# Token-major V through vector block transposes and a DRAM round trip; reordered tail output stores and gain multiplies

A Trainium2 kernel in Tile, reviewed for correctness before it was run.

## The reference

~~~python
import math
import jax, jax.numpy as jnp
from jax import lax
import numpy as np
D_MODEL = 1024
BATCH = 1
SEQ = 512
DEPTH = 1
DEC_BATCH = 8
DEC_SEQ = 4
PAST_LEN = 4096
PAGE_SIZE = 128
D_RNN = D_MODEL
N_LRU_BLOCKS = 8
LRU_BLOCK = D_RNN // N_LRU_BLOCKS
CONV_LRU = 4
LRU_C = 8.0
N_HEADS = 8
N_KV = 2
HEAD_DIM = D_MODEL // N_HEADS
WINDOW = 128
N_BUCKETS = 32
MAX_EXACT = N_BUCKETS // 2
MAX_DISTANCE = 128
D_FF = 4 * D_MODEL
CONV_FF = 3
EPS = 1e-6
Q_COLS = N_HEADS * HEAD_DIM
KV_COLS = N_KV * HEAD_DIM
IN_COLS = D_RNN + Q_COLS + 2 * KV_COLS + 2 * D_MODEL
kernel_name = "hawk_swa_sink_convffn_step"
def _rmsnorm(x, g):
    x32 = x.astype(jnp.float32)
    y = x32 * lax.rsqrt(jnp.mean(x32 * x32, axis=-1, keepdims=True) + EPS) * g.astype(jnp.float32)
    return y.astype(x.dtype)
def _causal_dwconv(x, prev, w, b):
    width = w.shape[0]
    xx = jnp.concatenate([prev.astype(x.dtype), x], axis=1)
    y = lax.conv_general_dilated(xx, w[:, None, :].astype(x.dtype), window_strides=(1,), padding='VALID',
                                 dimension_numbers=('NWC', 'WIO', 'NWC'), feature_group_count=x.shape[-1])
    return y + b.astype(x.dtype), xx[:, -(width - 1):]
def _rg_lru(x, h0, wr, br, wi, bi, lam, pos0):
    B, T, _ = x.shape
    x32 = x.astype(jnp.float32)
    xb = x32.reshape(B, T, N_LRU_BLOCKS, LRU_BLOCK)
    r = jax.nn.sigmoid(jnp.einsum('btnc,ncd->btnd', xb, wr.astype(jnp.float32)).reshape(B, T, D_RNN) + br.astype(jnp.float32))
    i = jax.nn.sigmoid(jnp.einsum('btnc,ncd->btnd', xb, wi.astype(jnp.float32)).reshape(B, T, D_RNN) + bi.astype(jnp.float32))
    log_a = -LRU_C * r * jax.nn.softplus(-lam.astype(jnp.float32))
    a = jnp.exp(log_a)
    mult = jnp.sqrt(jnp.maximum(-jnp.expm1(2.0 * log_a), 0.0))
    pos = pos0 + jnp.arange(T)
    mult = jnp.where((pos == 0)[None, :, None], 1.0, mult)
    bterm = mult * (i * x32)
    bterm = jnp.concatenate([bterm[:, :1] + a[:, :1] * h0.astype(jnp.float32)[:, None], bterm[:, 1:]], axis=1)
    def combine(left, right):
        a1, b1 = left
        a2, b2 = right
        return a1 * a2, a2 * b1 + b2
    _, h = lax.associative_scan(combine, (a, bterm), axis=1)
    return h.astype(x.dtype), h[:, -1]
def _t5_bucket(d):
    n = jnp.maximum(d, 0)
    nf = jnp.maximum(n, 1).astype(jnp.float32)
    large = MAX_EXACT + (jnp.log(nf / MAX_EXACT) / math.log(MAX_DISTANCE / MAX_EXACT)
                         * (N_BUCKETS - MAX_EXACT)).astype(jnp.int32)
    large = jnp.minimum(large, N_BUCKETS - 1)
    return jnp.where(n < MAX_EXACT, n, large)
def _band_attention(qb, kb, vb, d, valid, sink, rel_bias):
    B, N, Tq, H, HD = qb.shape
    Tk = kb.shape[2]
    G = H // N_KV
    qg = qb.reshape(B, N, Tq, N_KV, G, HD)
    s = jnp.einsum('bnqkgd,bnskd->bnkgqs', qg, kb).astype(jnp.float32) * (HD ** -0.5)
    bias = rel_bias.astype(jnp.float32)[_t5_bucket(d)]
    bias = jnp.transpose(bias, (2, 0, 1)).reshape(N_KV, G, Tq, Tk)
    s = jnp.where(valid[None, :, None, None], s + bias, -jnp.inf)
    sk = sink.astype(jnp.float32).reshape(1, 1, N_KV, G, 1, 1)
    m = jnp.maximum(jnp.max(s, axis=-1, keepdims=True), sk)
    p = jnp.exp(s - m)
    p = p / (jnp.sum(p, axis=-1, keepdims=True) + jnp.exp(sk - m))
    o = jnp.einsum('bnkgqs,bnskd->bnqkgd', p.astype(vb.dtype), vb)
    return o.reshape(B, N * Tq, H * HD)
def _mixer(h, lru_h0, lru_conv_prev, k_cache, v_cache, pos0, w_in, conv_w, conv_b, wr, br, wi, bi, lam,
           w_lru_o, w_attn_o, w_out, sink, rel_bias):
    B, T, _ = h.shape
    proj = h @ w_in
    c0 = D_RNN
    c1 = c0 + Q_COLS
    c2 = c1 + KV_COLS
    c3 = c2 + KV_COLS
    xr, q, k, v, g = jnp.split(proj, [c0, c1, c2, c3], axis=-1)
    g_lru, g_attn = jnp.split(g, 2, axis=-1)
    xc, conv_state = _causal_dwconv(xr, lru_conv_prev, conv_w, conv_b)
    lru_out, h_last = _rg_lru(xc, lru_h0, wr, br, wi, bi, lam, pos0)
    q = q.reshape(B, T, N_HEADS, HEAD_DIM)
    k = k.reshape(B, T, N_KV, HEAD_DIM)
    v = v.reshape(B, T, N_KV, HEAD_DIM)
    if k_cache is None:
        nb = T // WINDOW
        qb = q.reshape(B, nb, WINDOW, N_HEADS, HEAD_DIM)
        def blocks(z):
            zpad = jnp.concatenate([jnp.zeros((B, WINDOW) + z.shape[2:], z.dtype), z], axis=1)
            prev = zpad[:, :T].reshape(B, nb, WINDOW, N_KV, HEAD_DIM)
            cur = z.reshape(B, nb, WINDOW, N_KV, HEAD_DIM)
            return jnp.concatenate([prev, cur], axis=2)
        kb, vb = blocks(k), blocks(v)
        d = (jnp.arange(WINDOW)[:, None] + WINDOW) - jnp.arange(2 * WINDOW)[None, :]
        in_band = (d >= 0) & (d < WINDOW)
        key_exists = (jnp.arange(nb)[:, None, None] > 0) | (jnp.arange(2 * WINDOW)[None, None, :] >= WINDOW)
        valid = in_band[None] & key_exists
        attn = _band_attention(qb, kb, vb, d, valid, sink, rel_bias)
        k_state, v_state = k[:, -WINDOW:], v[:, -WINDOW:]
    else:
        kk = jnp.concatenate([k_cache.astype(k.dtype), k], axis=1)
        vv = jnp.concatenate([v_cache.astype(v.dtype), v], axis=1)
        d = (jnp.arange(T)[:, None] + WINDOW) - jnp.arange(WINDOW + T)[None, :]
        valid = ((d >= 0) & (d < WINDOW))[None]
        attn = _band_attention(q[:, None], kk[:, None], vv[:, None], d, valid, sink, rel_bias)
        k_state, v_state = kk[:, -WINDOW:], vv[:, -WINDOW:]
    merged = jax.nn.sigmoid(g_lru) * (lru_out @ w_lru_o) + jax.nn.sigmoid(g_attn) * (attn @ w_attn_o)
    return merged @ w_out, h_last, conv_state, k_state, v_state
def _conv_ffn(h, prev, w_up, conv_w, conv_b, w_down):
    u = h @ w_up
    u, conv_state = _causal_dwconv(u, prev, conv_w, conv_b)
    val, gate = jnp.split(u, 2, axis=-1)
    return (jax.nn.gelu(gate, approximate=True) * val) @ w_down, conv_state
def _layer(x, lru_h0, lru_conv_prev, k_cache, v_cache, ffn_prev, pos0, l,
           norm_mix_pre, norm_mix_post, norm_ffn_pre, norm_ffn_post, w_in, conv_lru_w, conv_lru_b,
           lru_wr, lru_br, lru_wi, lru_bi, lru_lambda, w_lru_o, w_attn_o, w_out, attn_sink, rel_bias,
           w_up, ffn_conv_w, ffn_conv_b, w_down):
    m, h_last, conv_state, k_state, v_state = _mixer(
        _rmsnorm(x, norm_mix_pre[l]), lru_h0, lru_conv_prev, k_cache, v_cache, pos0,
        w_in[l], conv_lru_w[l], conv_lru_b[l], lru_wr[l], lru_br[l], lru_wi[l], lru_bi[l], lru_lambda[l],
        w_lru_o[l], w_attn_o[l], w_out[l], attn_sink[l], rel_bias)
    x = x + _rmsnorm(m, norm_mix_post[l])
    f, ffn_state = _conv_ffn(_rmsnorm(x, norm_ffn_pre[l]), ffn_prev, w_up[l], ffn_conv_w[l], ffn_conv_b[l], w_down[l])
    x = x + _rmsnorm(f, norm_ffn_post[l])
    return x, h_last, conv_state, k_state, v_state, ffn_state
def setup_inputs(seed: int = 0) -> dict:
    key = jax.random.key(seed)
    ks = jax.random.split(key, 32)
    nrm = lambda k, shape, s: s * jax.random.normal(k, shape, jnp.float32)
    u = jax.random.uniform(ks[20], (DEPTH, D_RNN), jnp.float32, 0.9, 0.999)
    sa = u ** (1.0 / LRU_C)
    return {
        "x_prompt": nrm(ks[0], (BATCH, SEQ, D_MODEL), 1.0),
        "x_sample": nrm(ks[1], (DEC_BATCH, DEC_SEQ, D_MODEL), 1.0),
        "state_lru_h": nrm(ks[2], (DEPTH, DEC_BATCH, D_RNN), 0.5),
        "state_lru_conv": nrm(ks[3], (DEPTH, DEC_BATCH, CONV_LRU - 1, D_RNN), 1.0),
        "cache_win_k": nrm(ks[4], (DEPTH, DEC_BATCH, WINDOW, N_KV, HEAD_DIM), 1.0),
        "cache_win_v": nrm(ks[5], (DEPTH, DEC_BATCH, WINDOW, N_KV, HEAD_DIM), 1.0),
        "state_ffn_conv": nrm(ks[6], (DEPTH, DEC_BATCH, CONV_FF - 1, 2 * D_FF), 1.0),
        "norm_mix_pre": 1.0 + nrm(ks[7], (DEPTH, D_MODEL), 0.05),
        "norm_mix_post": 1.0 + nrm(ks[8], (DEPTH, D_MODEL), 0.05),
        "norm_ffn_pre": 1.0 + nrm(ks[9], (DEPTH, D_MODEL), 0.05),
        "norm_ffn_post": 1.0 + nrm(ks[10], (DEPTH, D_MODEL), 0.05),
        "w_in": nrm(ks[11], (DEPTH, D_MODEL, IN_COLS), D_MODEL ** -0.5),
        "conv_lru_w": nrm(ks[12], (DEPTH, CONV_LRU, D_RNN), CONV_LRU ** -0.5),
        "conv_lru_b": nrm(ks[13], (DEPTH, D_RNN), 0.01),
        "lru_wr": nrm(ks[14], (DEPTH, N_LRU_BLOCKS, LRU_BLOCK, LRU_BLOCK), LRU_BLOCK ** -0.5),
        "lru_br": nrm(ks[15], (DEPTH, D_RNN), 0.1),
        "lru_wi": nrm(ks[16], (DEPTH, N_LRU_BLOCKS, LRU_BLOCK, LRU_BLOCK), LRU_BLOCK ** -0.5),
        "lru_bi": nrm(ks[17], (DEPTH, D_RNN), 0.1),
        "lru_lambda": jnp.log(sa) - jnp.log1p(-sa),
        "w_lru_o": nrm(ks[18], (DEPTH, D_RNN, D_MODEL), D_RNN ** -0.5),
        "w_attn_o": nrm(ks[19], (DEPTH, Q_COLS, D_MODEL), Q_COLS ** -0.5),
        "w_out": nrm(ks[21], (DEPTH, D_MODEL, D_MODEL), D_MODEL ** -0.5),
        "attn_sink": nrm(ks[22], (DEPTH, N_HEADS), 1.0),
        "rel_bias": nrm(ks[23], (N_BUCKETS, N_HEADS), 0.5),
        "w_up": nrm(ks[24], (DEPTH, D_MODEL, 2 * D_FF), D_MODEL ** -0.5),
        "ffn_conv_w": nrm(ks[25], (DEPTH, CONV_FF, 2 * D_FF), CONV_FF ** -0.5),
        "ffn_conv_b": nrm(ks[26], (DEPTH, 2 * D_FF), 0.01),
        "w_down": nrm(ks[27], (DEPTH, D_FF, D_MODEL), D_FF ** -0.5),
    }
def reference(x_prompt, x_sample, state_lru_h, state_lru_conv, cache_win_k, cache_win_v, state_ffn_conv,
              norm_mix_pre, norm_mix_post, norm_ffn_pre, norm_ffn_post, w_in, conv_lru_w, conv_lru_b,
              lru_wr, lru_br, lru_wi, lru_bi, lru_lambda, w_lru_o, w_attn_o, w_out, attn_sink, rel_bias,
              w_up, ffn_conv_w, ffn_conv_b, w_down):
    weights = (norm_mix_pre, norm_mix_post, norm_ffn_pre, norm_ffn_post, w_in, conv_lru_w, conv_lru_b,
               lru_wr, lru_br, lru_wi, lru_bi, lru_lambda, w_lru_o, w_attn_o, w_out, attn_sink, rel_bias,
               w_up, ffn_conv_w, ffn_conv_b, w_down)
    bp = x_prompt.shape[0]
    yp, ys = x_prompt, x_sample
    p_h, p_c, p_k, p_v, p_f = [], [], [], [], []
    s_h, s_c, s_k, s_v, s_f = [], [], [], [], []
    for l in range(DEPTH):
        yp, h1, c1, k1, v1, f1 = _layer(
            yp, jnp.zeros((bp, D_RNN), jnp.float32), jnp.zeros((bp, CONV_LRU - 1, D_RNN), yp.dtype),
            None, None, jnp.zeros((bp, CONV_FF - 1, 2 * D_FF), yp.dtype), 0, l, *weights)
        p_h.append(h1); p_c.append(c1); p_k.append(k1); p_v.append(v1); p_f.append(f1)
        ys, h2, c2, k2, v2, f2 = _layer(
            ys, state_lru_h[l], state_lru_conv[l], cache_win_k[l], cache_win_v[l], state_ffn_conv[l],
            PAST_LEN, l, *weights)
        s_h.append(h2); s_c.append(c2); s_k.append(k2); s_v.append(v2); s_f.append(f2)
    return (yp, ys,
            jnp.stack(p_h), jnp.stack(p_c), jnp.stack(p_k), jnp.stack(p_v), jnp.stack(p_f),
            jnp.stack(s_h), jnp.stack(s_c), jnp.stack(s_k), jnp.stack(s_v), jnp.stack(s_f))
_drawn_inputs = setup_inputs
def setup_inputs(seed=0):
    import zlib
    import numpy as np
    out = dict(_drawn_inputs(seed))
    spreads = {}
    factors = {'ffn_conv_b': 6.958}
    for name, (base, spread) in spreads.items():
        noise = np.random.default_rng([zlib.crc32(name.encode()), seed]).standard_normal(out[name].shape)
        drawn = base * np.exp(spread * noise) if base else spread * noise
        out[name] = __import__('jax').numpy.asarray(drawn.astype(out[name].dtype))
    for name, factor in factors.items():
        out[name] = (out[name] * factor).astype(out[name].dtype)
    return out
~~~

## The kernel before

This version passed the check below.

Parts that the change does not touch are left out, as marked.

~~~python
import math
from contextlib import ExitStack
import numpy as np
import concourse.bass as bass
import concourse.tile as tile
from concourse import mybir
from concourse.masks import make_identity
from concourse._compat import with_exitstack
F32 = mybir.dt.float32
F32R = mybir.dt.float32r
AF = mybir.ActivationFunctionType
ALU = mybir.AluOpType
AX = mybir.AxisListType
P = 128
D = 1024
KD = D // P
SEQ = 512
DB = 8
DT = 4
NS = DB * DT
NT = SEQ + NS
HALF = ((0, 256), (256, NT))
HALF2 = ((0, 272), (272, NT))
HN = 272
BP = SEQ - HN
NH = 8
NKV = 2
HD = 128
WIN = 128
NBK = 32
DFF = 4096
FLAT = SEQ + 7 * DB
FLATU = SEQ + 6 * DB
NEG = -1.0e30
EPS = 1e-6
SCALE = HD ** -0.5
SKEY = 2 * WIN + NKV * NS
S_BUFS = 53
W_BUFS = 12
T_BUFS = 10
RAW_BUFS = 5
SLOT = 568
CH = 4
CHAIN = 10
AHEAD = 4
LOADS = 10
E_BUFS = 5
RG_APART = 0
APART = ()
DN_BUFS = 2
SUMS = (4, 3)
NORM_TICKS = (4, 1)
YS = (0.5, 0.5)
HP = 150
NSTART = (1, 1)
EARLY = 4
PLAIN = 6
FB = (0.5,)
LASTS = 6
HELD = 5
TY = 1
TX = 4
DNS = 5
TURNS = {0: (0, 1), 1: (2, 3)}
XTURNS = (8, 11, 14, 17, 20, 22, 24, 26)
LAST_PLACES = {29: ('p3', 'p1', 'a22'), 30: ('p3', 'p1', 'a22'), 31: ('p1', 'a22')}
FIRST = 5
ATTN = (8, 10, 12, 14, 16, 18, 20, 22, 24, 26, 29, 32, 35, 38, 40, 42)
SAMPLE = (41, 46)
WARM = 5
KEEP = 3
FILL = 1
TURNED = 8
GATES = (51, 53, 55, 57, 72, 73, 74, 75)
EXPS = (60, 61, 62, 63, 78, 79, 80, 81)
SCANS = (64, 65, 67, 69, 82, 83, 85, 86)
# ... lines 77 to 112 left out
def hawk_step(ctx, tc, I, O):
    nc = tc.nc
    act, dve, pool, pe = nc.scalar, nc.vector, nc.gpsimd, nc.tensor
    keep = ctx.enter_context(tc.tile_pool(name="const", bufs=1))
    sp = ctx.enter_context(tc.tile_pool(name="slots", bufs=S_BUFS))
    wp = ctx.enter_context(tc.tile_pool(name="wsplit", bufs=W_BUFS))
    tp = ctx.enter_context(tc.tile_pool(name="temps", bufs=T_BUFS))
    rp = ctx.enter_context(tc.tile_pool(name="raw", bufs=RAW_BUFS))
    smp = ctx.enter_context(tc.tile_pool(name="small", bufs=4))
    psm = ctx.enter_context(tc.tile_pool(name="psm", bufs=3, space=bass.MemoryType.PSUM))
    psx = ctx.enter_context(tc.tile_pool(name="psx", bufs=5, space=bass.MemoryType.PSUM))
    drp = ctx.enter_context(tc.tile_pool(name="scratch", bufs=1, space=bass.MemoryType.DRAM))
    ctx.enter_context(tc.manual_schedule(engines={pe.engine}))
    mixer = ExitStack()
    cp = mixer.enter_context(tc.tile_pool(name="mixer_const", bufs=1))
    mixer.enter_context(tc.manual_schedule(engines={act.engine, dve.engine, pool.engine}))
    def S(name, dt=F32):
        return sp.tile([P, SLOT], dt, tag="s", name=name)
    def T(name, dt=F32):
        return tp.tile([P, FLAT + 4], dt, tag="t", name=name)
    def RAW(name):
        return rp.tile([P, D], F32, tag="raw", name=name)
    def PM(name):
        return psm.tile([P, 512], F32, tag="mm", name=name)
    def PX(name):
        return psx.tile([P, 512], F32, tag="aux", name=name)
    def SM(name, shape, tag="sm"):
        return smp.tile(shape, F32, tag=tag, name=name)
    def f32(ap):
        return ap.bitcast(F32)
    def mm(out, l, r, start, stop):
        pe.matmul(out, l, r, start=start, stop=stop)
    def sub(out, a, b):
        dve.tensor_tensor(out=out, in0=a, in1=b, op=ALU.subtract)
    def mul(out, a, b):
        dve.tensor_tensor(out=out, in0=a, in1=b, op=ALU.mult)
    def add(out, a, b):
# ... lines 150 to 183 left out
    ones = keep.tile([P, P], F32, name="ones")
    pool.memset(ones, 1.0)
    ident = keep.tile([P, P], F32, name="ident")
    make_identity(nc, ident)
    epst = keep.tile([P, 1], F32, name="epst")
# ... lines 189 to 210 left out
    def wload(i):
        key = order[i]
        raw = wraw[i] = rp.tile([P, KD, P], F32, tag="raw", name="raw_" + wname(i))
# ... lines 214 to 227 left out
    def wsplit_hi(un, eng=None):
        i, u = un // 2, un % 2
        hl = []
        for x in "hl":
# ... lines 232 to 234 left out
            else:
                t_ = wp.tile([P, 4, P], F32R, tag="w", name=f"w{x}{u}_{wname(i)}")
# ... lines 237 to 248 left out
    class Full:
        def __init__(self, name, half=HALF):
            self.name, self.half, self.t = name, half, {}
        def alloc(self, k):
            new = S if k or self.name not in APART else (lambda nm, dt: cp.tile([P, SLOT], dt, name=nm))
# ... lines 254 to 307 left out
    TOK = [(i * P, P, xp[i * P:(i + 1) * P, :]) for i in range(4)] + [(SEQ, NS, xs)]
    rows_a = cp.tile([96, P], F32, name="rows_a")
    act.dma_start(out=rows_a[0:8, :], in_=I["norm_mix_pre"].rearrange("o (k p) -> (o k) p", p=P))
    warm = keep.tile([P, 1], F32, name="warm")
# ... lines 312 to 318 left out
    raw0 = wraw[0] = rp.tile([P, KD, P], F32, tag="raw", name="raw_" + wname(0))
# ... lines 320 to 325 left out
    relx = cp.tile([P, NH], F32, name="relx")
# ... lines 327 to 337 left out
    pv = keep.tile([P, 96], F32, name="pv")
    pvn = keep.tile([P, 24], F32, name="pvn")
# ... lines 340 to 348 left out
    G_PRE, C_W, C_B, C_BR, C_BI, C_LAM = 0, 32, 64, 72, 80, 88
    G_POST, G_FPRE, G_FPOST = 0, 8, 16
# ... lines 351 to 359 left out
    ss = cp.tile([P, 4, 5], F32, name="ss")
# ... lines 361 to 423 left out
    xdram = drp.tile([KD, P, NT], F32, name="xdram")
# ... lines 425 to 433 left out
    rep = cp.tile([P, NT], F32, name="rep")
    rq = cp.tile([P, 4], F32, name="rq")
    def turn_b(ks):
        tb.extend(PX(f"ps_tb{k}") for k in ks)
        for group in ((2, 3), (4,)):
            for k in ks:
                for i in group:
                    t0, n, _ = TOK[i]
                    pe.transpose(tb[k][:, t0 - 256:t0 - 256 + n], xtile(i, k), ident[:n, :n])
        for k in ks:
            last.append(lambda k=k, ps=tb[k]: hsplit(k, 1, ps[:, :288]))
        last.extend(lambda k=k, ps=tb[k]: keep_b(k, ps) for k in ks)
    ps_ohp = []
    def roots(i0, i1):
# ... lines 448 to 450 left out
        n = spans[-1][0] + spans[-1][1]
        last.append(lambda: xrstd(i0, i1))
        for o, w, i in spans:
            last.append(lambda o=o, w=w, i=i: dve.tensor_scalar(dg[:, o:o + w], ident[:, :w], ss[:, 1, i:i + 1], None,
                                                                ALU.mult))
        yield
        def spread_roots():
            ps = PX(f"ps_rep{i0}")
            mm(ps[:, 0:n], ones, dg[:, 0:n], True, True)
            if not i0:
                mm(ps[:NH, 256:256 + WIN], relx, ohp, True, True)
                ps_ohp.append(ps)
            act.copy(rep[:, t0:t0 + n], ps[:, 0:n])
        if i0:
# ... lines 465 to 467 left out
    def norms():
        xsquare(0, 1, True)
        yield from roots(0, 2)
        yield
        last.extend(lambda k=k: keep_a(k) for k in (0, 4, 1, 5, 2, 6))
        last.append(lambda: xsquares(2))
        yield
        turn_b(range(4))
        last.extend(lambda k=k: keep_a(k) for k in (3, 7))
        yield
        turn_b(range(4, KD))
        last.extend(lambda i=i: xsquares(i) for i in (3, 4))
        yield
        yield from roots(2, 5)
# ... lines 482 to 486 left out
    fv = keep.tile([P, 256], F32, name="fv")
    rows_f = cp.tile([P, 2, P], F32, name="rows_f")
# ... lines 489 to 492 left out
    cc = cp.tile([P, 8], F32, name="cc")
    cneg = cp.tile([P, 8], F32, name="cneg")
    la = cp.tile([P, 8], F32, name="la")
    lz = cp.tile([P, 8], F32, name="lz")
    lz2 = cp.tile([P, 8], F32, name="lz2")
    strow = drp.tile([32, D], F32, name="strow")
# ... lines 499 to 501 left out
    stT = cp.tile([P, KD, 32], F32, name="stT")
# ... lines 503 to 509 left out
    def params():
        ps = PX("ps_rows")
        pe.transpose(ps[:, 0:96], rows_a[:, :], ident[:96, :96])
        for z in range(2):
            pe.transpose(ps[:, (z + 1) * P:(z + 2) * P], rows_f[:, z, :], ident)
        yield
        dve.tensor_copy(pv[:, 8:96], ps[:, 8:96])
        dve.tensor_copy(fv, ps[:, 128:384])
        dve.tensor_scalar(pvn, pv[:, 8:32], -0.5, None, ALU.mult)
        yield 2
        lam = pv[:, C_LAM:C_LAM + 8]
        act.activation(la, lam, AF.Abs)
        act.activation(la, la, AF.Exp, scale=-1.0)
        dve.tensor_scalar(lz, la, 2.0, None, ALU.add)
        dve.reciprocal(lz, lz)
        yield
        pmul = lambda o, x, y: pool.tensor_tensor(out=o, in0=x, in1=y, op=ALU.mult)
        pmul(lz, lz, la)
        pmul(lz2, lz, lz)
# ... lines 529 to 539 left out
    sinkb = cp.tile([P, NH], F32, name="sinkb")
    nc.sync.dma_start(out=sinkb, in_=I["attn_sink"].partition_broadcast(P))
    hsel = cp.tile([P, NH], F32, name="hsel")
    nc.sync.dma_start(out=hsel, in_=I["c_hsel"])
    sinkr = cp.tile([P, 1], F32, name="sinkr")
    lt = cp.tile([P, DB // 2, NH, DT], F32, name="lt")
    pool.memset(lt, 0.0)
    rel4 = cp.tile([P, NH], F32, name="rel4")
    for t in range(DT):
        nc.sync.dma_start(out=rel4[32 * t:32 * t + 32, :], in_=I["rel_bias"])
    biasS = cp.tile([P, 2, SKEY], F32, name="biasS")
    rscr = drp.tile([NH, 3 * WIN], F32, name="rscr")
    rrep = [drp.tile([P, 6 * WIN], F32, name=f"rrep{hp}") for hp in range(4)]
    btab = {}
    rvec = T("rvec")[:NH, 0:3 * WIN]
    def attn_tables():
        pool.memset(rvec, NEG)
        yield
        mids.append(lambda: dve.tensor_copy(rvec[:, WIN:2 * WIN], ps_ohp[0][:NH, 256:256 + WIN]))
        mids.append(lambda: pool.dma_start(out=rscr, in_=rvec))
        yield
    def sample_tables():
# ... lines 562 to 567 left out
        for g in range(2):
            m_ = T(f"mk{g}")[:, 0:SKEY]
            nc.sync.dma_start(out=m_, in_=I["c_msk"][g])
            mk.append(m_)
        yield 2
        ps = PX("ps_bs")
        mm(ps[:, 0:SKEY], lt.rearrange("p b h t -> p (b h t)"), ohs, True, True)
        yield
# ... lines 576 to 588 left out
    def cache_shift():
        for src, dst in (("cache_win_k", "s_win_k"), ("cache_win_v", "s_win_v")):
            act.dma_start(out=O[dst][0, :, 0:WIN - DT, :, :].rearrange("b j k d -> b (j k d)"),
                           in_=I[src][0, :, DT:WIN, :, :].rearrange("b j k d -> b (j k d)"))
        yield
    qs = cp.tile([P, DB, NH, DT], F32, name="qs")
    kn = cp.tile([P, NKV, NS], F32, name="kn")
    vn = cp.tile([P, NKV, NS], F32, name="vn")
    Q, K, V, A = Full("q"), Full("k"), Full("v"), Full("a")
    def split_ps(X, k, a, ps, extra=()):
        n = HALF[a][1] - HALF[a][0]
        act.activation(X.get(k, a, 0), ps[:, :n], AF.Copy)
        for dst, src in extra:
            act.copy(dst, src)
        sub(X.get(k, a, 1), ps[:, :n], f32(X.get(k, a, 0)))
    def scaled(dst, ps, a):
        lo, hi = HALF[a]
        mul(dst, ps[:, :hi - lo], rep[:, lo:hi])
    def q_done(hd, a, ps):
        if a == 0:
            Q.alloc(hd)
            split_ps(Q, hd, a, ps)
        else:
            split_ps(Q, hd, a, ps, [(qs[:, :, hd, :], ps[:, 256:288].rearrange("p (b t) -> p b t", b=DB))])
    def k_out(kv, kt):
        px = PX(f"pk{kv}")
        pe.transpose(px[:, 0:P], kt, ident)
        yield
        ko = SM(f"kout{kv}", [P, P])
        dve.tensor_copy(ko, px[:, 0:P])
        pool.dma_start(out=O["p_win_k"][0, 0, :, kv, :], in_=ko)
        yield
    def k_done(kv, a, ps):
        t = T(f"ks{kv}_{a}")
        scaled(t[:, 0:HALF[a][1] - HALF[a][0]], ps, a)
        if a == 0:
            K.alloc(kv)
            last.append(lambda: split_ps(K, kv, a, t))
        else:
            kt = SM(f"klast{kv}", [P, P])
            last.append(lambda: split_ps(K, kv, a, t, [(kn[:, kv, :], t[:, 256:288]), (kt, t[:, 128:256])]))
            start_at(now[0] + 2, k_out(kv, kt))
    vtmp = {}
    def v_tok(kv, v):
        px = PX(f"pv{kv}")
        for n in range(4):
            pe.transpose(px[:, n * P:(n + 1) * P], v[:, n * P:(n + 1) * P], ident)
        yield
        vh, vl = V.alloc(kv)
        act.activation(vh[:, 0:512], px, AF.Copy)
        sub(vl[:, 0:512], px, f32(vh[:, 0:512]))
        vo = SM(f"vout{kv}", [P, P])
        dve.tensor_copy(vo, px[:, 384:512])
        pool.dma_start(out=O["p_win_v"][0, 0, :, kv, :], in_=vo)
        yield
    def v_done(kv, a, ps):
        lo, hi = HALF[a]
        if a == 0:
            vtmp[kv] = T(f"v{kv}")
        v = vtmp[kv]
        scaled(v[:, lo:hi], ps, a)
        if a == 1:
            act.copy(vn[:, kv, :], v[:, SEQ:NT])
            start_at(now[0] + 1, v_tok(kv, v))
    def softmax_a(s3, nh, sink, nm):
        st = SM("st_" + nm, [P, 6, 2], "st")
        mx, ng, sm, dn, ex = (st[:, z, :nh] for z in range(5))
        dve.tensor_reduce(mx, s3, AX.X, ALU.max)
        dve.tensor_tensor(out=mx, in0=mx, in1=sink, op=ALU.max)
        dve.tensor_scalar(ng, mx, -1.0, None, ALU.mult)
        sub(dn, sink, mx)
        for j in range(nh):
            act.activation(s3[:, j, :], s3[:, j, :], AF.Exp, bias=ng[:, j:j + 1], accum_out=sm[:, j:j + 1])
        act.activation(ex, dn, AF.Exp)
        return sm, ex
# ... lines 664 to 668 left out
    def scale_qs():
        r = rep[:, SEQ:NT].rearrange("p (b t) -> p b t", b=DB)
        for hd in range(NH):
            mul(qs[:, :, hd, :], qs[:, :, hd, :], r)
        yield
    pvps = {}
    tq = mixer.enter_context(tc.tile_pool(name="blocks", bufs=3))
    def attn_unit(hp, n):
# ... lines 677 to 680 left out
        kh, kl = (K.t[kv][j][:, k0:k0 + w] for j in range(2))
        ps = PX(f"psc{hp}_{n}")
        for j in range(2):
            qh, ql = (Q.t[2 * hp + j][z][:, n * P:(n + 1) * P] for z in range(2))
# ... lines 685 to 697 left out
        blocks = tq.tile([P, 512], F32, tag="q", name=f"pb{hp}_{n}")[:, 0:2 * w]
        dve.transpose(blocks.rearrange("p (b x q) -> p b x q", b=4, q=32),
                      s[:, 0:2 * w].rearrange("p (x b k) -> p b x k", b=4, k=32))
        rows = drp.tile([P, 2 * w], F32, name=f"pd{hp}_{n}")
        nc.sync.dma_start(out=rows, in_=blocks)
        yield
        pt = tq.tile([P, 512], F32, tag="q", name=f"pt{hp}_{n}")[:, 0:2 * w]
        src = rows.rearrange("(a k) (b x) -> b k a x", a=4, b=4)
        for b in range(4):
            nc.sync.dma_start(out=pt[32 * b:32 * b + 32].rearrange("p (a x) -> p a x", a=4), in_=src[b])
        yield 3
        tH, tL = T(f"tH{hp}_{n}", F32R), T(f"tL{hp}_{n}", F32R)
        act.activation(tH[:, 0:2 * w], pt, AF.Copy)
        sub(tL[:, 0:2 * w], pt, f32(tH[:, 0:2 * w]))
        yield
        if n % 2 == 0:
            pvps[hp] = PX(f"pvp{hp}_{np_}")
        pvp = pvps[hp]
        o = pvp[:, (n % 2) * 256:(n % 2 + 1) * 256]
        for ch in range(nk):
            vh, vl = (V.t[kv][z][:, k0 + ch * P:k0 + (ch + 1) * P] for z in range(2))
            th, tl = (x[:, 0:2 * w].rearrange("p (y c q) -> p c y q", c=nk, q=32)[:, ch] for x in (tH, tL))
            mm(o, vh, th, ch == 0, False)
            mm(o, vl, th, False, False)
            mm(o, vh, tl, False, ch == nk - 1)
        if n % 2 == 1:
            yield
            parts_ = []
            for j in range(2):
                hd = 2 * hp + j
                if np_ == 0:
                    A.alloc(hd)
                src = pvp.rearrange("p (y h q) -> p y h q", h=2, q=32)[:, :, j, :]
                oh, ol = (A.get(hd, 0, z) if np_ == 0 else A.t[hd][z][:, 256:512] for z in range(2))
                oh, ol = (x.rearrange("p (y q) -> p y q", q=32) for x in (oh, ol))
                act.activation(oh, src, AF.Copy)
                parts_.append((ol, src, oh))
            for ol, src, oh in parts_:
                sub(ol, src, f32(oh))
    vnt = cp.tile([NKV * NS, HD], F32, name="vnt")
    pso = [None]
    def sample_rows():
        px = PX("pkn")
        pe.transpose(px[:64, 0:P], kn.rearrange("p k n -> p (k n)"), ident)
        pe.transpose(px[:64, P:2 * P], vn.rearrange("p k n -> p (k n)"), ident)
        yield
        knt = SM("knt", [NKV * NS, HD])
        dve.tensor_copy(knt, px[:64, 0:P])
        dve.tensor_copy(vnt, px[:64, P:2 * P])
        for t_, dst in ((knt, "s_win_k"), (vnt, "s_win_v")):
            for kv in range(NKV):
                pool.dma_start(out=O[dst][0, :, WIN - DT:WIN, kv, :], in_=t_[kv * NS:(kv + 1) * NS, :])
        yield
    def sample_attn(g):
# ... lines 752 to 762 left out
        for half in range(2):
            kt = S(f"kcT{g}{half}")
            dve.transpose(kt[:, 0:512].rearrange("p (b k x) -> p k b x", b=2, k=NKV), kb4[:, :, 2 * half:2 * half + 2, :])
            kcT.append(kt)
        yield 1 + g
        ps = PX(f"pss{g}")
        qg = qs[:, 4 * g:4 * g + 4, :, :].rearrange("p b h t -> p (b h t)")
        mm(ps[:, 2 * WIN:SKEY], qg, kn.rearrange("p k n -> p (k n)"), True, True)
# ... lines 771 to 780 left out
        yield
        px = PX(f"pst{g}")
        pe.transpose(px[:, 0:P], s[:, 0:P], ident)
        pe.transpose(px[:, P:2 * P], s[:, P:2 * P], ident)
        pe.transpose(px[:64, 2 * P:3 * P], s[:, 2 * P:SKEY], ident)
        yield
        pt = T(f"spt{g}")
        dve.tensor_copy(pt[:, 0:2 * P], px[:, 0:2 * P])
        dve.tensor_copy(pt[:64, 2 * P:3 * P], px[:64, 2 * P:3 * P])
        yield
        if not g:
            yield
        po = PX(f"pso{g}")
        mm(po[:, 0:HD], pt[:64, 2 * P:3 * P], vnt, True, False)
        for kv in range(NKV):
# ... lines 796 to 801 left out
        yield
        px = PX(f"psot{g}")
        pe.transpose(px[:, 0:P], so, ident)
        yield
        ov = px[:, 0:P].rearrange("p (b h t) -> p b h t", b=4, h=NH)
        parts_ = [[A.t[hd][z][:, SEQ + 16 * g:SEQ + 16 * g + 16].rearrange("p (b t) -> p b t", b=4) for z in range(2)]
                  for hd in range(NH)]
        for hd, (oh, ol) in enumerate(parts_):
            act.activation(oh, ov[:, :, hd, :], AF.Copy)
        yield
        for hd, (oh, ol) in enumerate(parts_):
            sub(ol, ov[:, :, hd, :], f32(oh))
    stage = cp.tile([P, KD, 64], F32, name="stage")
    pool.memset(stage, 0.0)
    L = Full("l", HALF2)
    xrt, xc, rg, lt_t = {}, {}, {}, {}
    def xr_done(c, a, ps):
# ... lines 819 to 826 left out
        smpv = xr[:, SEQ + 3:SEQ + 3 + 7 * DB].rearrange("p (b i) -> p b i", b=DB)
        mul(xr[:, 259:515], ps[:, 0:256], rep[:, 256:512])
        mul(smpv[:, :, 3:7], ps[:, 256:288].rearrange("p (b t) -> p b t", b=DB),
            rep[:, SEQ:NT].rearrange("p (b t) -> p b t", b=DB))
        xc[c] = S(f"xc{c}")
        act.activation(xc[c][:, 0:FLAT], xr[:, 0:FLAT], AF.Identity, bias=pv[:, C_B + c:C_B + c + 1],
                       scale=pv[:, C_W + c:C_W + c + 1])
        taps.extend(lambda t=t: xr_tap(c, t) for t in range(1, 4))
# ... lines 835 to 843 left out
    def gates(c):
# ... lines 845 to 847 left out
        rg[c] = cp.tile([P, SLOT], F32, name=f"rg{c}") if c < RG_APART else S(f"rg{c}")
# ... lines 849 to 899 left out
    def lru_states():
        o_t = rp.tile([P, KD, 2, 32], F32, tag="raw", name="lru_rows")
# ... lines 902 to 947 left out
    sg, gl = {}, {}
    def gate_done(dst, c, name, raw):
        def f(a, ps):
            lo, hi = HALF[a]
# ... lines 952 to 956 left out
        return f
    def gate_later(dst, c):
        act.activation(dst[c][:, 0:NT], dst[c][:, 0:NT], AF.Sigmoid)
    for c in range(8):
# ... lines 961 to 986 left out
    M = Pairs("m")
# ... lines 988 to 1023 left out
    fp = ctx.enter_context(tc.tile_pool(name="ffn", bufs=1))
    pd = ctx.enter_context(tc.tile_pool(name="rawdn", bufs=DN_BUFS))
    trans = ExitStack()
    npool = trans.enter_context(tc.tile_pool(name="norm2", bufs=1))
    parts = {}
    def part_pool(which):
        if not parts:
            trans.close()
            parts["e"] = ctx.enter_context(tc.tile_pool(name="parts", bufs=E_BUFS))
            parts["p"] = ctx.enter_context(tc.tile_pool(name="psums", bufs=2))
        return parts[which]
    def EP(name):
        return part_pool("e").tile([P, HN], F32, tag="e", name=name)
    B = {}
# ... lines 1038 to 1045 left out
    x1d = drp.tile([KD, P, NT], F32, name="x1d")
# ... lines 1047 to 1050 left out
    def norm_chain(a, acc):
# ... lines 1052 to 1086 left out
        with tc.high_priority(offset=HP):
# ... lines 1088 to 1090 left out
            rep = root_newton(ps, n, *yw)
            def normed(c, dst):
                stt(dst, x1[c][:, lo:hi], pvn[:, G_FPRE + c:G_FPRE + c + 1], rep[:, :n], ALU.mult, ALU.mult)
            def first(k2):
# ... lines 1095 to 1114 left out
            for k2 in range(5):
                if k2 < 4:
                    n2[k2] = npool.tile([P, 2 * HN], F32, name=f"h2t{k2}")
# ... lines 1118 to 1155 left out
    sfT = fp.tile([P, 4, KD, 16, 2], F32, name="sfT")
    stage_p = fp.tile([P, KD, 2, 8], F32, name="stage_p")
# ... lines 1158 to 1171 left out
    QL = 32 // CH - 1
    XOF = {"a11": "b11", "a12": "b21", "p2": "t2", "p3": "t3", "p1": "t1", "p4": "b22", "a22": "t4"}
    ENDS = ("a11", "a12", "p2", "p3", "p1", "a22", "p4")
# ... lines 1175 to 1212 left out
    def load(key):
# ... lines 1214 to 1216 left out
        if key[0] == "dn":
# ... lines 1218 to 1220 left out
            else:
                raws[key] = raw = pd.tile([P, CH, P], F32, tag="d", name=nm)
# ... lines 1223 to 1228 left out
        else:
            raws[key] = raw = rp.tile([P, KD, P], F32, tag="raw", name=nm)
# ... lines 1231 to 1250 left out
    def sums(p_, part):
        w = {nm: source(("s", p_, nm)) for nm in ("p1", "p2", "p4", "a22")}
        if part == 0:
            raws["p3", p_] = part_pool("p").tile([P, 4, P], F32, tag="p", name=f"p3_{p_}")
# ... lines 1255 to 1259 left out
    def do_high(key):
        src, hl = source(key), []
        for x in "hl":
# ... lines 1263 to 1265 left out
            else:
                t_ = wp.tile([P, 4, P], F32R, tag="w", name=nm)
# ... lines 1268 to 1336 left out
    F = Full("f")
# ... lines 1338 to 1388 left out
    def plain(kind, j, u, a):
        if u == 0:
            qps[j, a] = PX(f"pq{a}_{j}")
        if kind == "e" and a == 1 and u == 0:
            nc.sync.dma_start(out=utile(j)[:, 2:2 + HN], in_=kept(j))
# ... lines 1394 to 1397 left out
    def pair(p_, nm):
        jv, jg = p_, 32 + p_
        ps, e = pst.setdefault(p_, {}), e_.setdefault(p_, {})
        bank = {"a11": "x", "a12": "z", "p2": "x", "p3": "y", "p1": "x", "p4": "w" if p_ in apart else "x",
                "a22": "y"}[nm]
        start = bank not in ps
        if start:
            ps[bank] = PX(f"pu{bank}_{p_}")
        product(ps[bank], usplit["s", p_, nm], XOF[nm], start, nm in ("a12", "p4", "a22") or bank == "x" and nm == "p1" and p_ in apart)
        z = ps[bank][:, :HN]
        def taken(nm_):
            e[nm_] = EP(f"{nm_}_{p_}")
            act.copy(e[nm_], z)
        def u4_c22():
            taken("u4")
            ug = utile(jg)
            for o, y in zip(halves2(ug, ps["y"]), halves2(ug, e["u4"])):
                sub(o[0], o[1], y[1])
        def c11():
            add(utile(jv)[:, 2:2 + HN], e["e1"], z)
# ... lines 1418 to 1425 left out
        def c21():
            sub(ut[jg][:, 2:2 + HN], z, e["u2"])
            states(jv if p_ < 31 else jg)
        if nm in ("a11", "a12", "p2", "p1", "p4", "a22"):
            f = {"a11": lambda: taken("e1"), "a12": c11, "p2": lambda: taken("u2"), "p1": u4_c22, "p4": c12, "a22": c21}[nm]
            result(f)
        if p_ == 31 and nm in ("a22", "p4"):
# ... lines 1433 to 1442 left out
    def down(q, c, a, done):
        lo, hi = HALF[a]
        wide[0] += wide[0] > 0
        ps = (PX if wide[0] % 2 else PM)(f"pmdn_{q}_{c}_{a}")
        for k in range(CH):
            wh, wl = (usplit["dl", k, c // 4][j][:, c % 4, :] if q == QL else usplit["dn", q, c][j][:, k, :]
# ... lines 1449 to 1454 left out
    def down_done(q, c):
        def f(a, ps):
            lo, hi = HALF[a]
            if q == 0:
                if a == 0:
                    ft[c] = S(f"ft{c}")
                act.activation(ft[c][:, lo:hi], ps[:, :hi - lo], AF.Copy)
            else:
                add(ft[c][:, lo:hi], ft[c][:, lo:hi], ps[:, :hi - lo])
# ... lines 1464 to 1470 left out
    xrows = drp.tile([2 * P, D], F32, name="xrows")
    def x1_turn(c):
# ... lines 1473 to 1476 left out
        yield 1.5
        dst = xrows.rearrange("(y q) (k a d) -> k a q y d", q=32, a=4, d=32)
        src = t_[:, 256:512].rearrange("p (y d) -> p y d", d=32)
        for a in range(4):
            nc.sync.dma_start(out=dst[c, a], in_=src[32 * a:32 * a + 32])
            yield 0.5
    def blocks2(buf, j, src):
        o = buf.rearrange("p (b i c d) -> p c i b d", i=2, b=4, c=4)[:, j]
        dve.transpose(o, src.rearrange("p (i b q) -> p i b q", i=2, b=4))
    def rows2(buf, rows, nm):
        dr = drp.tile([P, D], F32, name=f"{nm}_blocks")
        nc.sync.dma_start(out=dr, in_=buf)
        src = dr.rearrange("(a q) (b x) -> b q a x", a=4, b=4)
        for b in range(4):
            nc.sync.dma_start(out=rows[32 * b:32 * b + 32].rearrange("q (a x) -> q a x", a=4), in_=src[b])
        r = rows.rearrange("p (a i c d) -> p i c a d", a=4, i=2, c=4)
        return [r[:, i] for i in range(2)]
    def by_block(ap):
# ... lines 1495 to 1519 left out
    order_.enter_context(tc.manual_schedule(engines={act.engine, dve.engine}))
    for z in range(0, len(early), 2):
        for u in range(2):
            for j in early[z:z + 2]:
# ... lines 1524 to 1531 left out
    for i, x in enumerate(plan):
        more[0] = min(4, max(0, i - len(plan) + LASTS))
        if x[0] == "s":
            pair(*x[1:])
# ... lines 1536 to 1544 left out
        if x[0] == "s" and x[2] == "a11" and x[1] in XTURNS:
            start_at(now[0] + 1, x1_turn(XTURNS.index(x[1])))
        if i == len(plan) - 8:
            start_at(now[0] + 1, x1_again())
            start_at(now[0] + 3, ffn_states(3, 4))
        for g0, g1, p_ in ((0, 2, 19), (2, 3, 27)):
            if x == ("s", p_, "a22"):
                start_at(now[0] + 3, ffn_states(g0, g1))
    yp, ys = O["y_p"][0], O["y_s"].rearrange("b t d -> (b t) d")
    sq7 = {}
    def finish_b(acc):
        lo, hi = HALF[1]
        n = hi - lo
        ps = total([acc, sq7], n, "o1")
        yield FB[0]
        rep = root_newton(ps, n, *root_table(ps, n, "o1"))
        for c in range(8):
            f_ = ft[c][:, lo:hi]
            stt(f_, f_, pvn[:, G_FPOST + c:G_FPOST + c + 1], rep[:, :n], ALU.mult, ALU.mult)
            pool.tensor_tensor(out=f_, in0=f_, in1=x1r[c][:, lo:hi], op=ALU.add)
            if c % 2:
                yield 0.5
                for z in (c - 3, c - 2) + ((6, 7) if c == 7 else ()):
                    if z >= 0:
                        y_blocks(z)
    yb = {}
    def samples_out():
        src = yb["s"][:, 0:256].rearrange("p (c d) -> p c d", c=8)
        dst = ys.rearrange("q (c a d) -> a q c d", a=4, d=32)
        for a in range(4):
            pool.dma_start(out=dst[a], in_=src[32 * a:32 * a + 32])
    def y_blocks(c):
        if c == 0:
            yb["p"], yb["s"] = T("yb_p"), T("yb_s")
        dve.transpose(yb["s"][:, 32 * c:32 * c + 32], ft[c][:, SEQ:NT])
        if c > 3:
            return
        o = yb["p"][:, 0:512].rearrange("p (b c d) -> p c b d", b=4, c=4)
        dve.transpose(o[:, c], ft[c][:, 2 * P:3 * P].rearrange("p (b q) -> p b q", b=4))
        if c == 3:
            dst = yp[2 * P:3 * P, 0:512].rearrange("(b q) (c a d) -> a b q c d", b=4, a=4, d=32)
            src = yb["p"][:, 0:512].rearrange("p (b c d) -> p b c d", b=4, c=4)
            for a in range(4):
                for b in range(4):
                    nc.sync.dma_start(out=dst[a, b], in_=src[32 * a:32 * a + 32, b])
    yo_ = {}
    def rows_t(i, kks=(0, 1)):
        t0, nn, _ = TOK[i]
        if i not in yo_:
            yo_[i] = RAW(f"yo{i}")
        o = yo_[i]
        for kk in kks:
            px = PX(f"pyo{i}_{kk}")
            for j in range(4):
                pe.transpose(px[:nn, j * P:(j + 1) * P], ft[4 * kk + j][:, t0:t0 + nn], ident)
            act.copy(o[:nn, kk * 512:(kk + 1) * 512], px[:nn, :])
        cols = slice(512 * kks[0], 512 * kks[-1] + 512)
        return lambda q=nc.sync: q.dma_start(out=yp[t0:t0 + nn, cols], in_=o[:nn, cols])
    sq7 = T("sq7")
    frow, fgs = {}, {}
    tbuf = {}
    def block_turn(z):
        if z == 0:
            tbuf[0] = RAW("fblock")
        blocks2(tbuf[0], z, ft[z][:, 0:2 * P])
        if z == 3:
# ... lines 1611 to 1624 left out
    def turned():
        px = PX("pfo")
        for j in range(4):
            pe.transpose(px[:, j * P:(j + 1) * P], ft[4 + j][:, 0:P], ident)
        row = T("frow0_1")[:, 0:512]
        frow[0, 1] = by_block(row)
        later(1, act.copy, row, px)
    ssq = SM("ssq", [P, 2, 3], "ssq")
    dve.memset(ssq, 0.0)
    def tokens(i, kk):
        ps = PM(f"ptok{i}_{kk}")
        t = slice(i * P, (i + 1) * P)
        for k in range(CH):
            wh, wl = (usplit["dl", k, kk][j].rearrange("p k n -> p (k n)") for j in range(2))
            fh, fl = (F.t[QL * CH + k][j][:, t] for j in range(2))
            mm(ps, fh, wh, k == 0, False)
            mm(ps, fl, wh, False, False)
            mm(ps, fh, wl, False, k == CH - 1)
        return ps
    def tokens_done(i, kk, ps):
        fr = T(f"fr{i}_{kk}")[:, 0:512]
        add(by_block(fr), frow[i, kk], by_block(ps[:, 0:512]))
        jk = T(f"jk{i}_{kk}")[:, 0:512]
        act.activation(jk, fr, AF.Square, accum_out=ssq[:, i, kk:kk + 1])
        fg = fgs[i, kk] = T(f"fg{i}_{kk}")[:, 0:512]
        g = gpost[:, kk * 512:(kk + 1) * 512]
        if i or kk:
            mul(fg, fr, g)
        else:
            pool.tensor_tensor(out=fg, in0=fr, in1=g, op=ALU.mult)
    def rstd(i):
        add(ssq[:, i, 0:1], ssq[:, i, 0:1], ssq[:, i, 1:2])
        st = SM(f"nst_t{i}", [P, 3], "nst_t")
        v, r, s_ = (st[:, z:z + 1] for z in range(3))
        newton_rstd(r, v, s_, ssq[:, i, 0:1])
        return r
    def ends(z):
        ps = PM(f"pend{z}")
        o = ps[:, 0:256]
        for k in range(CH):
            wh, wl = (usplit["dl", k, 1][j].rearrange("p k n -> p (k n)")[:, 256 * z:256 * z + 256]
                      for j in range(2))
            fh, fl = (F.t[QL * CH + k][j][:, P:2 * P] for j in range(2))
            pe.matmul(o, fh, wh, start=k == 0, stop=False, skip_group_check=True)
            if k == 0:
                for j in range(2):
                    pe.matmul(ps[:, j * P:(j + 1) * P], ft[4 + 2 * z + j][:, P:2 * P], ident, start=False, stop=False,
                              skip_group_check=True)
            pe.matmul(o, fl, wh, start=False, stop=False, skip_group_check=True)
            pe.matmul(o, fh, wl, start=False, stop=k == CH - 1, skip_group_check=True)
        return o
    def ends_square(z, o):
        act.activation(T(f"jke{z}")[:, 0:256], o, AF.Square, accum_out=ssq[:, 1, 1 + z:2 + z])
    def ends_gain(z, o):
        mul(fgs[1, 1][:, 256 * z:256 * z + 256], o, gpost[:, 512 + 256 * z:768 + 256 * z])
    def tokens_out(i, r, z):
        o = fgs[i, z]
        stt(o, o, r, xtok[i, z], ALU.mult, ALU.add)
        return lambda: nc.sync.dma_start(out=yp[i * P:(i + 1) * P, z * 512:(z + 1) * 512], in_=o)
    acc = T("acc31")
    gpost = RAW("gpost")
    nc.sync.dma_start(out=gpost, in_=I["norm_ffn_post"][0].partition_broadcast(P))
    for i in range(2):
        xtok[i] = RAW(f"xtok{i}")
        nc.sync.dma_start(out=xtok[i], in_=xrows[i * P:(i + 1) * P, :])
        for z in range(2):
            xtok[i, z] = xtok[i][:, 512 * z:512 * z + 512]
    order_.enter_context(tc.manual_schedule(engines={nc.sync.engine}))
    for c in range(8):
        down(QL, c, 1, last_done(c, acc))
        if c == 7:
            wide[0] = 0
        if c == 5:
            act.activation(warm, epst, AF.Abs_reciprocal_sqrt)
        slot()
    start_at(now[0] + 1, finish_b(acc))
    for _, q, c, a in held:
        down(q, c, a, down_done(q, c))
        slot(0)
    for i, kk in ((0, 0), (0, 1), (1, 0)):
        ps = tokens(i, kk)
        if (i, kk) == (0, 0):
            slot(0)
            turned()
        slot(0)
        tokens_done(i, kk, ps)
        if (i, kk) == (0, 1):
            r0 = rstd(0)
    while todo or side:
        slot(0)
    samples_out()
    outs = [tokens_out(0, r0, z) for z in range(2)]
    for f in outs:
        f()
    fgs[1, 1] = T("fg1_1")[:, 0:512]
    st = SM("nst_t1", [P, 5], "nst_t1")
    v, r, s_, b_, h_ = (st[:, z:z + 1] for z in range(5))
    o = ends(0)
    ends_square(0, o)
    add(b_, ssq[:, 1, 0:1], ssq[:, 1, 1:2])
    dve.tensor_scalar(b_, b_, 1.0 / D, EPS, ALU.mult, ALU.add)
    dve.tensor_scalar(h_, b_, -0.5, 0.0, ALU.mult, ALU.add)
    ends_gain(0, o)
    o = ends(1)
    ends_square(1, o)
    yo = [rows_t(3, (0,))]
    act.activation(r, ssq[:, 1, 2:3], AF.Abs_reciprocal_sqrt, scale=1.0 / D, bias=b_)
    stt(v, ssq[:, 1, 2:3], -0.5 / D, h_, ALU.mult, ALU.add)
    ends_gain(1, o)
    yo += [rows_t(3, (1,)), rows_t(2, (1,))]
    stt(s_, r, r, v, ALU.mult, ALU.mult)
    stt(r, s_, 1.5, r, ALU.add, ALU.mult)
    xo = [tokens_out(1, r, z) for z in range(2)]
    for f in yo[:2] + xo:
        f()
# ... lines 1740 to 1742 left out
_INS = ["x_prompt", "x_sample", "state_lru_h", "state_lru_conv", "cache_win_k", "cache_win_v", "state_ffn_conv",
# ... lines 1744 to 1746 left out
_OUTS = [("y_p", (1, 512, 1024)), ("y_s", (8, 4, 1024)), ("p_lru_h", (1, 1, 1024)), ("p_lru_conv", (1, 1, 3, 1024)),
         ("p_win_k", (1, 1, 128, 2, 128)), ("p_win_v", (1, 1, 128, 2, 128)), ("p_ffn_conv", (1, 1, 2, 8192)),
         ("s_lru_h", (1, 8, 1024)), ("s_lru_conv", (1, 8, 3, 1024)), ("s_win_k", (1, 8, 128, 2, 128)),
         ("s_win_v", (1, 8, 128, 2, 128)), ("s_ffn_conv", (1, 8, 2, 8192))]
def kernel(**inputs):
# ... lines 1752 to 1755 left out
    for name in _INS:
        a = np.ascontiguousarray(inputs[name])
        arrays[f"in_{name}_dram"] = a
        I[name] = nc.dram_tensor(f"in_{name}_dram", a.shape, mybir.dt.from_np(a.dtype), kind="ExternalInput").ap()
    for name, a in _shape_constants().items():
        arrays[f"in_{name}_dram"] = a
        I[name] = nc.dram_tensor(f"in_{name}_dram", a.shape, mybir.dt.from_np(a.dtype), kind="ExternalInput").ap()
    for i, (name, shape) in enumerate(_OUTS):
        O[name] = nc.dram_tensor(f"out_{i}_dram", shape, F32, kind="ExternalOutput").ap()
    with tile.TileContext(nc) as tc:
        hawk_step(tc, I, O)
    r = _run(nc, [arrays], core_ids=[0])
    return tuple(r.results[0][f"out_{i}_dram"] for i in range(len(_OUTS)))
~~~

## The change

The change takes V's transposition off TensorE and PSUM. The vector engine transposes 32x32 blocks, a DRAM scratch tile regroups them across partitions, and one strided read then feeds the high/low split and the `p_win_v` output. At the tail, the sixteen small stores of the third token block are cut into batches of ten, three and the rest, so that the first token block's stores are not queued behind all of them. The gain multiplies are deferred so that squares and sums come first, and the first block's rows go out before the last token product is finished.

~~~diff
--- before.py
+++ after.py
@@ -629,18 +629,24 @@
             last.append(lambda: split_ps(K, kv, a, t, [(kn[:, kv, :], t[:, 256:288]), (kt, t[:, 128:256])]))
             start_at(now[0] + 2, k_out(kv, kt))
     vtmp = {}
     def v_tok(kv, v):
-        px = PX(f"pv{kv}")
-        for n in range(4):
-            pe.transpose(px[:, n * P:(n + 1) * P], v[:, n * P:(n + 1) * P], ident)
-        yield
-        vh, vl = V.alloc(kv)
-        act.activation(vh[:, 0:512], px, AF.Copy)
-        sub(vl[:, 0:512], px, f32(vh[:, 0:512]))
-        vo = SM(f"vout{kv}", [P, P])
-        dve.tensor_copy(vo, px[:, 384:512])
-        pool.dma_start(out=O["p_win_v"][0, 0, :, kv, :], in_=vo)
+        vb = T(f"vb{kv}")[:, 0:512]
+        dve.transpose(vb.rearrange("p (b n d) -> p n b d", b=4, n=4),
+                      v[:, 0:512].rearrange("p (n b q) -> p n b q", n=4, b=4))
+        rows = drp.tile([P, 512], F32, name=f"vrows{kv}")
+        pool.dma_start(out=rows, in_=vb)
+        yield
+        src = rows.rearrange("(a q) (b x) -> b q a x", a=4, b=4)
+        for b in range(4):
+            pool.dma_start(out=v[32 * b:32 * b + 32, 0:512].rearrange("p (a x) -> p a x", a=4), in_=src[b])
+        yield 3
+        vh, vl = (x[:, 0:512].rearrange("p (n a d) -> p n a d", n=4, a=4) for x in V.alloc(kv))
+        vt = v[:, 0:512].rearrange("p (a n d) -> p n a d", a=4, n=4)
+        act.activation(vh, vt, AF.Copy)
+        sub(vl, vt, f32(vh))
+        yield
+        pool.dma_start(out=O["p_win_v"][0, 0, :, kv, :].rearrange("t (a d) -> t a d", a=4), in_=vt[:, 3])
         yield
     def v_done(kv, a, ps):
         lo, hi = HALF[a]
         if a == 0:
@@ -1566,9 +1572,9 @@
                 yield 0.5
                 for z in (c - 3, c - 2) + ((6, 7) if c == 7 else ()):
                     if z >= 0:
                         y_blocks(z)
-    yb = {}
+    yb, pieces = {}, []
     def samples_out():
         src = yb["s"][:, 0:256].rearrange("p (c d) -> p c d", c=8)
         dst = ys.rearrange("q (c a d) -> a q c d", a=4, d=32)
         for a in range(4):
@@ -1585,9 +1591,14 @@
             dst = yp[2 * P:3 * P, 0:512].rearrange("(b q) (c a d) -> a b q c d", b=4, a=4, d=32)
             src = yb["p"][:, 0:512].rearrange("p (b c d) -> p b c d", b=4, c=4)
             for a in range(4):
                 for b in range(4):
-                    nc.sync.dma_start(out=dst[a, b], in_=src[32 * a:32 * a + 32, b])
+                    pieces.append(lambda a=a, b=b: nc.sync.dma_start(out=dst[a, b], in_=src[32 * a:32 * a + 32, b]))
+            send(10)
+    def send(n):
+        for f in pieces[:n]:
+            f()
+        del pieces[:n]
     yo_ = {}
     def rows_t(i, kks=(0, 1)):
         t0, nn, _ = TOK[i]
         if i not in yo_:
@@ -1646,13 +1657,9 @@
         add(by_block(fr), frow[i, kk], by_block(ps[:, 0:512]))
         jk = T(f"jk{i}_{kk}")[:, 0:512]
         act.activation(jk, fr, AF.Square, accum_out=ssq[:, i, kk:kk + 1])
         fg = fgs[i, kk] = T(f"fg{i}_{kk}")[:, 0:512]
-        g = gpost[:, kk * 512:(kk + 1) * 512]
-        if i or kk:
-            mul(fg, fr, g)
-        else:
-            pool.tensor_tensor(out=fg, in0=fr, in1=g, op=ALU.mult)
+        return lambda: mul(fg, fr, gpost[:, kk * 512:(kk + 1) * 512])
     def rstd(i):
         add(ssq[:, i, 0:1], ssq[:, i, 0:1], ssq[:, i, 1:2])
         st = SM(f"nst_t{i}", [P, 3], "nst_t")
         v, r, s_ = (st[:, z:z + 1] for z in range(3))
@@ -1700,23 +1707,29 @@
     start_at(now[0] + 1, finish_b(acc))
     for _, q, c, a in held:
         down(q, c, a, down_done(q, c))
         slot(0)
-    for i, kk in ((0, 0), (0, 1), (1, 0)):
+    gains = []
+    for i, kk in ((0, 0), (0, 1)):
         ps = tokens(i, kk)
-        if (i, kk) == (0, 0):
+        if not kk:
             slot(0)
             turned()
         slot(0)
-        tokens_done(i, kk, ps)
-        if (i, kk) == (0, 1):
-            r0 = rstd(0)
+        gains.append(tokens_done(i, kk, ps))
+    for f in gains:
+        f()
+    r0 = rstd(0)
+    ps = tokens(1, 0)
+    tokens_out(0, r0, 0)()
+    send(3)
+    gain = tokens_done(1, 0, ps)
+    tokens_out(0, r0, 1)()
+    send(len(pieces))
     while todo or side:
         slot(0)
     samples_out()
-    outs = [tokens_out(0, r0, z) for z in range(2)]
-    for f in outs:
-        f()
+    gain()
     fgs[1, 1] = T("fg1_1")[:, 0:512]
     st = SM("nst_t1", [P, 5], "nst_t1")
     v, r, s_, b_, h_ = (st[:, z:z + 1] for z in range(5))
     o = ends(0)
~~~

## The check

The check is the build for the chip, then a run in the instruction-level simulator with its race detector on. The run must end, and the outputs must be finite and agree with the reference within bounds. The ways it can end:

A. it passes
B. a data race: two accesses to the same memory (SBUF, PSUM or DRAM) that nothing orders, a PSUM bank conflict among them
C. a semaphore race: a wait that different increments can meet, or an increment or clear that is not ordered with a wait and can change what the wait sees
D. deadlock or hang: instructions wait on each other for ever, whether the build finds the cycle, the simulator stops, or the run times out
E. NaN or inf turns up in an output or on the way
F. wrong values: finite, but they differ from the reference by more than the check allows
G. a read of memory that was never written or still holds another tile's data, or an access out of bounds
H. the build refuses the kernel: no space, an operand or instruction that the hardware rules do not allow, or a check of the builder such as low-precision accumulation
I. the chip stops the program with an error

## The review, before the run

**V layout.** `v` holds feature 32a+d on partitions and token 128n+32b+q on the free axis.
- The block transpose writes `vb[32a+q, 128b+32n+d]`.
- `rows.rearrange("(a q) (b x) -> b q a x", a=4, b=4)` has x = 32n+d. The four loads therefore give `v[32b+q, 128a+32n+d]`, which is token 128n+32b+q, feature 32a+d.
- `vt`, read as `"p (a n d) -> p n a d"`, against `vh` as `(n a d)`, puts that value at column 128n+32a+d. `attn_unit` slices exactly this.
- `vt[:, 3]` is tokens 384 to 511, which is the `p_win_v` window.

**In-place reuse of `v`.** The transpose reads columns 0:512, and `v_done` has written all of them before `v_tok` starts. The return loads overwrite the same columns. They depend on `rows`, then `vb`, then the transpose, and Tile also records the write-after-read on `v`. `act.copy(vn[:, kv, :], v[:, SEQ:NT])` reads columns 512:544, which the loads never touch. The DRAM write and read of `rows` are tracked as for `attn_unit`'s `pd` tiles. Sharing the Pool queue does not order this read after that write, as the Trainium skill's DMA page says, so the generated semaphore carries this dependency.

**Operand shapes and dtypes.** `sub(vl, vt, f32(vh))` has three free dimensions, as the existing `rows2`/`by_block` operands do. `dve.transpose` already runs on such views in `blocks2`. The F32R halves are still produced by an ACT copy and a subtract. All compute operands start at partition 0, and the DMAs step partitions only in dim 0 on the SBUF side.

**Tick order of `V.alloc`.** It used to run one tick after `v_tok` started and now runs about four ticks after (`yield`, then `yield 3`). An attention unit needs `V.t[kv]` only after its score step, `yield`, `yield 3` and `yield`. The first unit starts at tick 8, so its V product falls at about tick 14 or later. With `FIRST = 5`, V's second half plausibly lands by tick 9 or 10. That is enough or nearly so, but the projection order is not shown. This place deserves the least trust. A miss would be a missing key while building.

**T slots (10) in the mixer.** Each `vb` adds one tile for a short time, and `v` lives about four ticks longer. The visible neighbours are `ks`, `mk0`/`mk1`, `tH`/`tL` and `rvec`, all short. No set of ten tiles appears to be held only by later instructions on the same engine, though hidden users of the tag remain.

**Completeness of the sixteen stores.** `send(len(pieces))` now runs before the final `while todo or side`. If `y_blocks(3)` ran only in that loop, six stores would be lost.
- `finish_b` starts at N+1. Its yields of 0.5 put `y_blocks(3)` at N+3, or at N+5 if every half tick rounds up.
- The held loop passes three slots, and the token loop adds three, so six pass before `send(3)`.
- The batches are then 10 + 3 + 3 = 16. The lambdas bind `a` and `b` by default argument, and `src`/`dst` belong to the one `c == 3` call.

**T slots in the tail.** When `fr1_0` is first written, the tiles held by later work are `yb_p`, `yb_s` and `fg0_1`, with `fg0_0` leaving by its store. Even counting `fr`, `jk` and `frow0_1`, the deferred gains stay below ten. `fg` tiles are created early but take a slot only at the multiply.

**Gains and sums.** `rstd(0)` follows both squares. `tokens_out(0, ...)` follows the gains and `rstd(0)`. `gain()` precedes every use of `fgs[1, 0]`. `frow[0, 1]` still has two slots between `turned()` and its reader.

**PSUM.** Two `PX` tiles disappear. The token products keep the three `PM` banks, each released by its add.

**Sync queue.** The manual order only moves stores. Each waits on DVE work earlier in the code, so no cycle appears.

**Numerics.** The block transposes and the DMA copies here move bits only. Moving one multiply from Pool to DVE changes nothing material.

Chances: A 80%, B 4%, C 1%, D 5%, E 1%, F 3%, G 2%, H 4%, I 0%.

Forecast: A.

## The result

The version passed the check. It also gave the right result on a Trainium2 chip.

## Which parts matter

Each of these was run through the same check:

- the change without its part at lines 633 to 642 (from `px = PX(f"pv{kv}")`) of the kernel before: passed the check

## Why

The version passed the check and gave the right result on the chip. The change without its V part, at lines 633 to 642, passed too. The tail reordering therefore holds on its own, and the V part adds nothing that breaks the whole. The V part without the tail change was not run.

**V layout.** Before the round trip, `v[32a+d, 128n+32b+q]` holds feature 32a+d of token 128n+32b+q.
- The block transpose gives `vb[32a+q, 128b+32n+d]`.
- The four loads through `rows.rearrange("(a q) (b x) -> b q a x", a=4, b=4)` give `v[32b+q, 128a+32n+d]`.
- Reading that as `"p (a n d) -> p n a d"` and writing it as `(n a d)` puts the value at column 128n+32a+d, the layout the old TensorE transposes left.

Using `(n a d)` on the `vt` side as well would have mixed feature blocks with token blocks. The values would have been finite but wrong, in both the attention output and `p_win_v`.

**Overwriting `v` in place.** The loads write `v[:, 0:512]`, which `dve.transpose` read earlier. The chain runs transpose, `vb`, `rows`, loads, and Tile tracks each link from the accesses. The sample columns 512:544, read by `act.copy(vn[:, kv, :], v[:, SEQ:NT])`, lie outside the overwritten range. The output store reads `vt[:, 3]` after the loads, so it sees tokens 384 to 511.

**V ready for its reader.** `V.alloc` now runs about four ticks into `v_tok` instead of one. The version built and agreed with the reference, so `V.t[kv]` existed, with the new data, when `attn_unit` read it. The margin is not settled, because the tick machinery and the projection plan are left out.

**The sixteen stores.** `y_blocks(3)` appends all sixteen lambdas and then calls `send(10)`. `finish_b` starts one tick after N, its first yield is 0.5, and three more yields of 0.5 precede `y_blocks(3)`, which gives N+3 if half ticks add exactly; the code that counts ticks is left out. `send(3)` and `send(len(pieces))` then take the other six. The default arguments `a=a, b=b` matter: without them every lambda would have used the last `a` and `b`, and most of these rows would never have been stored. Had `y_blocks(3)` run only in the closing `while todo or side`, six stores would have been lost. Either slip would leave parts of `y_p` unwritten, and the run with the tail part alone shows neither happened.

**Deferred gains.** `tokens_done` returns the multiply instead of issuing it. The two gains of block 0 run before `rstd(0)` and `tokens_out(0, ...)`. `gain()` runs before `xo`, the only later reader of `fgs[1, 0]`. A forgotten `gain()` would have made `stt(o, o, r, ...)` read a tile that was never written.

**Slots.** No slot deadlock was found. Each `vb` adds a short-lived `T` tile, and the two `PX` tiles named `pv` disappear. How many of the ten `T` slots stay free at the tightest point is not shown.

## On a chip

The chip result was right, which supports the ordering used here, but the evidence names only that one result. The Trainium skill's DMA page says DMAs on one queue are not ordered by that queue, so the write of `rows` and the loads back rest on the completion semaphore that Tile generates. Nothing shown varies the chip's timing around that wait.

## The review in hindsight

The forecast of A was right. The deciding step was the index trace: `vb[32a+q, 128b+32n+d]`, then `v[32b+q, 128a+32n+d]`, then column 128n+32a+d. It closed the wrong-values risk of the V layout from visible lines.

The batch count for the sixteen stores, 10 + 3 + 3, was also right. The run with the tail part alone shows that `y_blocks(3)` had filled the list before `send(len(pieces))`; it does not show at which tick.

The place given least trust, the tick at which `V.alloc` runs, could not be closed from the visible code, and the review said so: "That is enough or nearly so, but the projection order is not shown." It held. The `T` slot count was likewise an estimate over a tag with hidden users. The review hedged it for the mixer only, and the build found no deadlock.

## What to carry to other kernels

When a transpose is replaced by block transposes and a regrouping through DRAM, write one element's index through every view and compare the last one with the layout the reader slices. When stores are turned into deferred closures, check that loop variables are bound at creation and that the last flush comes after the tick that fills the list. When a DMA reads back what another DMA wrote, look for the dependency that produces a completion wait, since the Trainium skill's DMA page says a shared queue does not order them.
